# Output-projection weights: gating and hi/lo split moved into the background generator and staged through DRAM

A Trainium2 kernel in Tile, reviewed for correctness before it was run.

## The reference

~~~python
import jax, jax.numpy as jnp
from jax import lax
import numpy as np
D_MODEL = 1024
BATCH = 1
SEQ = 1024
DEPTH = 1
MIX_A = D_MODEL // 2
MIX_B = D_MODEL - MIX_A
CHUNK = 128
A_GROUPS = 4
A_GROUP_DIM = MIX_A // A_GROUPS
B_HEAD_DIM = 64
B_HEADS = MIX_B // B_HEAD_DIM
LORA_W = 64
LORA_A = 64
LORA_G = 160
RWKV_COLS = 3 * MIX_B + LORA_W + LORA_A + LORA_G
IN_COLS = 2 * MIX_A + RWKV_COLS
FFN_HIDDEN = ((8 * D_MODEL + 3 * 256 - 1) // (3 * 256)) * 256
ALPHA = (2 * DEPTH) ** 0.25
BETA = (8 * DEPTH) ** -0.25
LN_EPS = 1e-5
GN_EPS = 64e-5
kernel_name = "hybrid_gmlp_rwkv7_deepnorm_adaln"
def layer_norm(x, g, b, eps=LN_EPS):
    xf = x.astype(jnp.float32)
    mu = jnp.mean(xf, axis=-1, keepdims=True)
    var = jnp.mean(jnp.square(xf - mu), axis=-1, keepdims=True)
    y = (xf - mu) * lax.rsqrt(var + eps)
    return (y * g.astype(jnp.float32) + b.astype(jnp.float32)).astype(x.dtype)
def token_shift(p):
    return jnp.pad(p, ((0, 0), (1, 0), (0, 0)))[:, :-1]
def gmlp_spatial_gating(pu, pv, ln_g, ln_b, w_s, b_s):
    B, S, _ = pu.shape
    nc = S // CHUNK
    u = jax.nn.gelu(pu)
    v = layer_norm(jax.nn.gelu(pv), ln_g, ln_b)
    vc = v.reshape(B, nc, CHUNK, A_GROUPS, A_GROUP_DIM)
    mask = jnp.tril(jnp.ones((CHUNK, CHUNK), dtype=w_s.dtype))
    s = jnp.einsum('gts,bnsgd->bntgd', w_s * mask, vc) + b_s.T[None, None, :, :, None]
    return u * s.reshape(B, S, MIX_A)
def _rwkv7_step(S, inp):
    r, w, k, v, a, b = inp
    sa = jnp.einsum('bhij,bhj->bhi', S, a)
    S = S * w[:, :, None, :] + sa[..., None] * b[:, :, None, :] + v[..., None] * k[:, :, None, :]
    y = jnp.einsum('bhij,bhj->bhi', S, r)
    return S, y
def rwkv7_time_mix(p, mu, w0, w_up, a0, a_up, g_up, k_k, k_a, r_k, lnx_g, lnx_b):
    B, S, _ = p.shape
    p = p + (token_shift(p) - p) * mu
    r, k, v = p[..., :MIX_B], p[..., MIX_B:2 * MIX_B], p[..., 2 * MIX_B:3 * MIX_B]
    o = 3 * MIX_B
    wd = p[..., o:o + LORA_W]
    ad = p[..., o + LORA_W:o + LORA_W + LORA_A]
    gd = p[..., o + LORA_W + LORA_A:]
    f32 = jnp.float32
    wlog = -jax.nn.softplus(-(w0 + jnp.tanh(wd) @ w_up).astype(f32)) - 0.5
    decay = jnp.exp(-jnp.exp(wlog))
    a = jax.nn.sigmoid((a0 + ad @ a_up).astype(f32))
    g = jax.nn.sigmoid(gd) @ g_up
    rf, kf, vf = r.astype(f32), k.astype(f32), v.astype(f32)
    heads = lambda t: t.reshape(B, S, B_HEADS, B_HEAD_DIM)
    kk = heads(kf * k_k.astype(f32))
    kk = kk / jnp.maximum(jnp.sqrt(jnp.sum(kk * kk, axis=-1, keepdims=True)), 1e-12)
    kf = kf * (1.0 + (a - 1.0) * k_a.astype(f32))
    rh, kh, vh, wh, ah = heads(rf), heads(kf), heads(vf), heads(decay), heads(a)
    xs = tuple(jnp.swapaxes(t, 0, 1) for t in (rh, wh, kh, vh, -kk, kk * ah))
    S0 = jnp.zeros((B, B_HEADS, B_HEAD_DIM, B_HEAD_DIM), f32)
    _, y = lax.scan(_rwkv7_step, S0, xs)
    y = jnp.swapaxes(y, 0, 1)
    mu_y = jnp.mean(y, axis=-1, keepdims=True)
    var_y = jnp.mean(jnp.square(y - mu_y), axis=-1, keepdims=True)
    y = ((y - mu_y) * lax.rsqrt(var_y + GN_EPS)).reshape(B, S, MIX_B)
    y = y * lnx_g.astype(f32) + lnx_b.astype(f32)
    bonus = jnp.sum(rh * kh * r_k.astype(f32), axis=-1, keepdims=True) * vh
    y = y + bonus.reshape(B, S, MIX_B)
    return (y * g.astype(f32)).astype(p.dtype)
def setup_inputs(seed: int = 0) -> dict:
    key = jax.random.key(seed)
    ks = jax.random.split(key, 32)
    L, D = DEPTH, D_MODEL
    f32 = jnp.float32
    nrm = lambda k, shape, s: jax.random.normal(k, shape, f32) * s
    return {
        "x": nrm(ks[0], (BATCH, SEQ, D), 1.0),
        "c": nrm(ks[1], (BATCH, D), 1.0),
        "emb_ln_g": 1.0 + nrm(ks[2], (D,), 0.05),
        "emb_ln_b": nrm(ks[3], (D,), 0.02),
        "w_ada": nrm(ks[4], (L, D, 6 * D), 0.5 * D ** -0.5),
        "b_ada": nrm(ks[5], (L, 6 * D), 0.02),
        "w_in": nrm(ks[6], (L, D, IN_COLS), D ** -0.5),
        "mu_shift": jax.random.uniform(ks[7], (L, RWKV_COLS), f32),
        "sg_ln_g": 1.0 + nrm(ks[8], (L, MIX_A), 0.05),
        "sg_ln_b": nrm(ks[9], (L, MIX_A), 0.02),
        "w_s": nrm(ks[10], (L, A_GROUPS, CHUNK, CHUNK), CHUNK ** -0.5),
        "b_s": 1.0 + nrm(ks[11], (L, A_GROUPS, CHUNK), 0.1),
        "w0": jax.random.uniform(ks[12], (L, MIX_B), f32, -6.0, 1.0),
        "w_up": nrm(ks[13], (L, LORA_W, MIX_B), LORA_W ** -0.5),
        "a0": nrm(ks[14], (L, MIX_B), 0.1),
        "a_up": nrm(ks[15], (L, LORA_A, MIX_B), LORA_A ** -0.5),
        "g_up": nrm(ks[16], (L, LORA_G, MIX_B), LORA_G ** -0.5),
        "k_k": 0.85 + nrm(ks[17], (L, MIX_B), 0.05),
        "k_a": 1.0 + nrm(ks[18], (L, MIX_B), 0.05),
        "r_k": nrm(ks[19], (L, B_HEADS, B_HEAD_DIM), 0.1),
        "lnx_g": 1.0 + nrm(ks[20], (L, MIX_B), 0.05),
        "lnx_b": nrm(ks[21], (L, MIX_B), 0.02),
        "w_out": nrm(ks[22], (L, D, D), BETA * D ** -0.5),
        "ln1_g": 1.0 + nrm(ks[23], (L, D), 0.05),
        "ln1_b": nrm(ks[24], (L, D), 0.02),
        "w_ffn_in": nrm(ks[25], (L, D, 2 * FFN_HIDDEN), D ** -0.5),
        "w_ffn_out": nrm(ks[26], (L, FFN_HIDDEN, D), BETA * FFN_HIDDEN ** -0.5),
        "ln2_g": 1.0 + nrm(ks[27], (L, D), 0.05),
        "ln2_b": nrm(ks[28], (L, D), 0.02),
    }
def reference(x, c, emb_ln_g, emb_ln_b, w_ada, b_ada, w_in, mu_shift, sg_ln_g, sg_ln_b, w_s, b_s,
              w0, w_up, a0, a_up, g_up, k_k, k_a, r_k, lnx_g, lnx_b, w_out, ln1_g, ln1_b,
              w_ffn_in, w_ffn_out, ln2_g, ln2_b):
    x = layer_norm(x, emb_ln_g, emb_ln_b)
    cs = jax.nn.silu(c)
    for l in range(DEPTH):
        mod = cs @ w_ada[l] + b_ada[l]
        sh1, sc1, gt1, sh2, sc2, gt2 = [m[:, None, :] for m in jnp.split(mod, 6, axis=-1)]
        h = x * (1.0 + sc1) + sh1
        p = h @ w_in[l]
        y_a = gmlp_spatial_gating(p[..., :MIX_A], p[..., MIX_A:2 * MIX_A],
                                  sg_ln_g[l], sg_ln_b[l], w_s[l], b_s[l])
        y_b = rwkv7_time_mix(p[..., 2 * MIX_A:], mu_shift[l], w0[l], w_up[l], a0[l], a_up[l],
                             g_up[l], k_k[l], k_a[l], r_k[l], lnx_g[l], lnx_b[l])
        mix = jnp.concatenate([y_a, y_b], axis=-1) @ w_out[l]
        x = layer_norm(ALPHA * x + gt1 * mix, ln1_g[l], ln1_b[l])
        h = x * (1.0 + sc2) + sh2
        gu = h @ w_ffn_in[l]
        f = (jax.nn.silu(gu[..., :FFN_HIDDEN]) * gu[..., FFN_HIDDEN:]) @ w_ffn_out[l]
        x = layer_norm(ALPHA * x + gt2 * f, ln2_g[l], ln2_b[l])
    return x
_drawn_inputs = setup_inputs
def setup_inputs(seed=0):
    import zlib
    import numpy as np
    out = dict(_drawn_inputs(seed))
    spreads = {}
    factors = {'emb_ln_b': 2.949,
     'b_ada': 4.681,
     'sg_ln_g': 29.054,
     'sg_ln_b': 64.0,
     'b_s': 6.948,
     'w_up': 8.0,
     'a0': 8.0,
     'a_up': 2.76,
     'k_k': 61.137,
     'k_a': 8.0,
     'r_k': 3.532,
     'lnx_g': 28.231,
     'lnx_b': 64.0,
     'ln1_b': 2.848,
     'ln2_b': 2.741}
    for name, (base, spread) in spreads.items():
        noise = np.random.default_rng([zlib.crc32(name.encode()), seed]).standard_normal(out[name].shape)
        drawn = base * np.exp(spread * noise) if base else spread * noise
        out[name] = __import__('jax').numpy.asarray(drawn.astype(out[name].dtype))
    for name, factor in factors.items():
        out[name] = (out[name] * factor).astype(out[name].dtype)
    return out
~~~

## The kernel before

This version passed the check below.

Parts that the change does not touch are left out, as marked.

~~~python
import math
from contextlib import ExitStack
import concourse.bass as bass
import concourse.tile as tile
from concourse import mybir
from concourse.masks import make_identity
from concourse._compat import with_exitstack
F32 = mybir.dt.float32
F32R = mybir.dt.float32r
F16 = mybir.dt.float16
AF = mybir.ActivationFunctionType
ALU = mybir.AluOpType
PSUM = bass.MemoryType.PSUM
DRAM = bass.MemoryType.DRAM
P = 128
S = 1024
D = 1024
NK = D // P
MIX = 512
FFN = 2816
NF = FFN // P
NH = NF // 2
ALPHA = 2.0 ** 0.25
LN_EPS = 1e-5
GN_EPS = 64e-5
KAPPA = math.exp(-0.5)
C = 64
TS = 1024.0
LAG = 24
FILL = 1
FILL2 = 3.6
FILLP = 3.25
LAGL = 24
FILL3 = 3.6
PJ0 = 11
NZ = 7
MIXN = 3
FILLM = 6
WABUF = 4
XBUF = 14
NA = 1
NBB = 2
HRI = 1
WLV = (0,)
NM = 3
NSML = 3
HLG = 9
NCOL = 3
RLATE = 10
MODC = 0.5
GDEL = 7
# ... lines 52 to 55 left out
EB = 0
H2V = (0, 1, 2, 3, 7)
A1G = (0, 2)
OM = ()
OS = ()
OY = 4
OA = 2
KO = (0, 1, 2, 4, 5, 6, 3, 7)
MB = (3, 3, 3, 3)
MP = 8
SD0 = 8
W4, W5 = 7, 5
GELU_A = math.sqrt(2.0 / math.pi)
GELU_B = math.sqrt(0.044715)
@with_exitstack
def kernel_body(ctx, tc, inp, out, dbg=None):
    nc = tc.nc
    dbg = dbg or {}
    V, A, G, T = nc.vector, nc.scalar, nc.gpsimd, nc.tensor
    def dump(name, ap, fn=None):
        if name in dbg:
            d = dbg[name]
            nc.sync.dma_start(fn(d) if fn else d, ap)
    def f(ap):
        return ap.bitcast(F32)
    const = ctx.enter_context(tc.tile_pool(name="const", bufs=1))
    dram = ctx.enter_context(tc.tile_pool(name="dram", bufs=1, space=DRAM))
    wp = ctx.enter_context(tc.tile_pool(name="wp", bufs=5))
    psA = ctx.enter_context(tc.tile_pool(name="psA", bufs=3, space=PSUM))
    psR = ctx.enter_context(tc.tile_pool(name="psR", bufs=5, space=PSUM))
    def pmm(name):
        return psA.tile([P, 512], F32, tag="mm", name=name)
    def pst(name):
        return psR.tile([P, 512], F32, tag="rk", name=name)
    actx = ExitStack()
    ca = actx.enter_context(tc.tile_pool(name="ca", bufs=1))
    y_dram = dram.tile([D, S], F32, name="y_dram")
    x1_dram = dram.tile([S, D], F32, name="x1_dram")
    g_dram = dram.tile([MIX, S], F32, name="g_dram")
    v_dram = dram.tile([S, MIX], F32, name="v_dram")
    w_dram = dram.tile([P, 4, 2, P], F32, name="w_dram")
    gt_dram = dram.tile([16, P], F32, name="gt_dram")
    def cst(shape, name, pool=None, dt=F32):
        return (pool or const).tile(shape, dt, tag=name, name=name)
    ident = cst([P, P], "ident")
    make_identity(nc, ident)
    ones1 = cst([P, 1], "ones1")
    G.memset(ones1, 1.0)
    nhalf = cst([P, 16], "nhalf")
    G.memset(nhalf, -0.5)
    hctx = ExitStack()
    wctx = ExitStack()
    with tc.using_default_side("right"):
        cst([P, 88], "gapr", ctx.enter_context(tc.tile_pool(name="gr", bufs=1)))
        hp = hctx.enter_context(tc.tile_pool(name="hp", bufs=1))
        agp = hctx.enter_context(tc.tile_pool(name="agp", bufs=1))
    hh = hp.tile([P, NK, S], F32R, tag="hh", name="hh")
    hl = hp.tile([P, NK, S], F32R, tag="hl", name="hl")
    ag, ab = (agp.tile([P, D], F32, tag=n, name=n) for n in ("ag", "ab"))
    ra = actx.enter_context(tc.tile_pool(name="ra", bufs=1))
# ... lines 116 to 119 left out
    lora = ra.tile([P, S], F32, tag="lora", name="lora")
    wup = ra.tile([P, MIX], F32, tag="wup", name="wup")
    rkv = actx.enter_context(tc.tile_pool(name="rkv", bufs=NZ))
    sctx = ExitStack()
    st = sctx.enter_context(tc.tile_pool(name="st", bufs=1))
    xs = []
    for t in range(8):
        x = st.tile([P, D], F32, tag="x", name=f"x{t}", bufs=XBUF)
        if t < 4:
            nc.sync.dma_start(x, inp["x"][0, t * P:(t + 1) * P, :])
        xs.append(x)
    stg = cst([P, P], "stg", st)
# ... lines 132 to 134 left out
    stg2 = cst([48, P], "stg2", st)
    nc.scalar.dma_start(stg2, inp["b_ada"][0].rearrange("(r w) -> r w", w=P))
    bada = cst([P, 48], "bada")
    stc = cst([8, P], "stc", st)
    nc.scalar.dma_start(stc, inp["c"][0].rearrange("(r w) -> r w", w=P))
    vecs = [("eg", inp["emb_ln_g"]), ("eb", inp["emb_ln_b"])]
    vecs += [("g1", inp["ln1_g"][0]), ("b1", inp["ln1_b"][0]), ("mu", inp["mu_shift"][0][0:1792]),
             ("mut", inp["mu_shift"][0][1792:1824]), ("mu1", inp["mu_shift"][0][1792:1824]), ("mu2", inp["mu_shift"][0][1792:1824]), ("sgg", inp["sg_ln_g"][0]), ("sgb", inp["sg_ln_b"][0]),
             ("w0", inp["w0"][0]), ("a0", inp["a0"][0]), ("k_k", inp["k_k"][0]), ("k_a", inp["k_a"][0]),
             ("r_k", inp["r_k"][0].rearrange("h d -> (h d)")), ("lxg", inp["lnx_g"][0]), ("lxb", inp["lnx_b"][0])]
    loads = []
    for i, (n, ap) in enumerate(vecs):
# ... lines 147 to 168 left out
    s1c, b1c, s2c, b2c = (cst([P, NK], n) for n in ("s1c", "b1c", "s2c", "b2c"))
    modc = cst([P, 48], "modc")
    csl = cst([P, 8], "csl")
    rst, nmr = cst([P, 8], "rst"), cst([P, 8], "nmr")
    def ln_stats(pool, src, n, eps, rstd, nmean, tag, pin=lambda i: i):
        st = pool.tile([P, n // 512, 6], F32, tag=tag + "st", name=tag + "st")
        for i in range(n // 512):
            pin(V.bn_stats(out=st[:, i, :], in_=src[:, i * 512:(i + 1) * 512]))
        mv = pool.tile([P, 2], F32, tag=tag + "mv", name=tag + "mv")
        pin(V.bn_aggr(out=mv, in_=st))
        ve = pool.tile([P, 1], F32, tag=tag + "ve", name=tag + "ve")
# ... lines 180 to 182 left out
    def wload(src, n):
        wr = wp.tile([P, NK, n], F32, tag="w", name="wr")
        nc.sync.dma_start(wr, src.rearrange("(k p) n -> p k n", p=P))
        return wr
    def wsplit(wr, eng=V, alloc=None):
        shape = [int(s) for s in wr.shape]
        alloc = alloc or (lambda name: wp.tile(shape, F32R, tag="w", name=name))
        wh = alloc("wh")
        A.activation(wh, wr, AF.Copy)
        wl = alloc("wl")
        eng.tensor_tensor(out=wl, in0=wr, in1=f(wh), op=ALU.subtract)
        return wh, wl
    def mm_ws(w, xh, xl, m, alloc, name="mm", res=None):
# ... lines 196 to 207 left out
    def drain(gen):
        while True:
            try:
                next(gen)
            except StopIteration as e:
                return e.value
    w_in = inp["w_in"][0]
    w_ada = inp["w_ada"][0]
    def ada(b, pool):
        acc = pool.tile([P, 1024], F32, tag="acc", name="acc", bufs=2)
        for k in range(NK):
            wa = pool.tile([P, 1024], F32, tag="wa", name="wa", bufs=WABUF)
            nc.sync.dma_start(wa.rearrange("p (j n) -> p j n", j=2),
                              w_ada[k * P:(k + 1) * P, 0:2048].rearrange("p (j n) -> p j n", j=4)[:, b:4:2, :])
            if k == 0:
                i = V.tensor_scalar(out=acc, in0=wa, scalar1=csl[:, 0:1], scalar2=None, op0=ALU.mult)
            else:
                i = V.scalar_tensor_tensor(out=acc, in0=wa, scalar=csl[:, k:k + 1], in1=acc, op0=ALU.mult, op1=ALU.add)
            if b:
                tc.keep_in_program_order(i)
            yield 2
        pm = pst("pm")
        for j in range(8):
            T.matmul(pm[:, j:j + 1], acc[:, j * P:(j + 1) * P], ones1, start=True, stop=True)
        m = modc.rearrange("p (j x) -> p j x", x=4)[:, b:4:2, :]
        i = V.tensor_tensor(out=m, in0=pm[:, 0:8].rearrange("p (j x) -> p j x", x=4),
                        in1=bada.rearrange("p (j x) -> p j x", x=4)[:, b:4:2, :], op=ALU.add)
# ... lines 235 to 239 left out
    with sctx:
        pc = pst("pc")
        T.transpose(pc[:, 0:8], stc, ident[0:8, 0:8])
        ct = st.tile([P, 8], F32, tag="ct", name="ct")
        V.tensor_copy(ct, pc[:, 0:8])
# ... lines 245 to 247 left out
        def hrs(hf):
# ... lines 249 to 251 left out
            hr[hf] = [st.tile([P, 2, 512], F32, tag="x", name=f"hr{hf}{k}", bufs=XBUF) for k in range(4)]
            for k in range(NK):
                pt = (pmm if hf and k % 2 else pst)("pt")
                for t in range(4):
                    T.transpose(pt[:, t * P:(t + 1) * P], xs[hf * 4 + t][:, k * P:(k + 1) * P], ident)
                if k % 4:
                    A.activation(hr[hf][k // 2][:, k % 2, :], pt, AF.Copy)
# ... lines 259 to 262 left out
        inx = lambda name: st.tile([P, NK, P], F32R, tag="x", name=name, bufs=XBUF)
        mods = [ada(b, st) for b in range(2)]
        for k in range(NK):
# ... lines 266 to 268 left out
            for dst, src in loads[0:NSML]:
                nc.sync.dma_start(dst, src)
            del loads[0:NSML]
            if k == 3:
                hrs(0)
        for t in range(4, 8):
            nc.sync.dma_start(xs[t], inp["x"][0, t * P:(t + 1) * P, :])
        pc = pst("pc")
        T.transpose(pc[:, 0:P], stg, ident)
        V.tensor_copy(cols, pc[:, 0:P])
        pc = pst("pc")
        T.transpose(pc[:, 0:48], stg2, ident[0:48, 0:48])
        V.tensor_copy(bada, pc[:, 0:48])
        wfirst.append((wload(w_in[:, 2688:2816], P), P))
        wr = wp.tile([P, NK, 96], F32, tag="w", name="wr")
        for i in range(3):
            nc.sync.dma_start(wr[:, :, 32 * i:32 * i + 32], w_in[:, 2816:2848].rearrange("(k p) n -> p k n", p=P))
        wfirst.append((wr, 96))
        wfirst = [(wsplit(w, V if i in WLV else G, None if i else inx), m) for i, (w, m) in enumerate(wfirst)]
        pfirst = [[None, None] for _ in range(3)]
        def some(i, hf, k0, k1):
# ... lines 290 to 293 left out
            for k in range(k0, k1):
                T.matmul(ps, wh[:, k, 0:m], hh[:, k, cs], start=(k == 0), stop=False)
                T.matmul(ps, wh[:, k, 0:m], hl[:, k, cs], start=False, stop=False)
                T.matmul(ps, wl[:, k, 0:m], hh[:, k, cs], start=False, stop=(k == NK - 1))
        def makeh(b, hf, g=None, n0=0):
            for k in range(4 * b, 4 * b + 4):
                cs, hk = slice(hf * 512, hf * 512 + 512), hr[hf][k // 2][:, k % 2, :]
                A.activation(hh[:, k, cs], hk, AF.Identity, bias=b1c[:, k:k + 1], scale=s1c[:, k:k + 1])
                late = [G.tensor_scalar(out=hk, in0=hk, scalar1=s1c[:, k:k + 1], scalar2=b1c[:, k:k + 1],
                                        op0=ALU.mult, op1=ALU.add),
                        (G if k % 4 == HLG else V).tensor_tensor(out=hl[:, k, cs], in0=hk, in1=f(hh)[:, k, cs], op=ALU.subtract)]
                if g and k % 4 >= n0:
                    tc.keep_in_program_order(late[1])
# ... lines 307 to 333 left out
        with masks:
            i64 = cst([P, C], "i64", ca)
            G.tensor_tensor(out=i64, in0=ident[:, 0:64], in1=ident[:, 64:128], op=ALU.add)
            G.memset(bo, 0.0)
            G.memset(bo[0:64, 0:64], 1.0)
# ... lines 339 to 343 left out
            G.tensor_scalar(out=cen, in0=bo, scalar1=-1.0 / 64, scalar2=None, op0=ALU.mult)
            G.tensor_tensor(out=cen, in0=cen, in1=ident, op=ALU.add)
            msk = cst([P, P], "msk", st)
            G.memset(msk, 1.0)
            LV = (1, 2, 4, 8, 16, 32)
# ... lines 349 to 386 left out
        def sx(shape, name, dt=F32):
            return st.tile(shape, dt, tag="x", name=name, bufs=XBUF)
# ... lines 389 to 394 left out
        def shift(pp, z0, z1, m, mi):
            mu, om = cl("mu", mi), omu[:, mi:mi + 1]
            bd = ra.tile([P, 1], F32, tag="bd", name="bd", bufs=2)
# ... lines 398 to 421 left out
        for q in range(4):
            for hf in range(2):
# ... lines 424 to 429 left out
                go = st.tile([P, 512], F32, tag="go", name="go", bufs=2)
                A.activation(go, pg, AF.Copy)
                nc.scalar.dma_start(g_dram[qs, ts], go)
        wsr = st.tile([P, 4, P], F32, tag="wsr", name="wsr")
# ... lines 434 to 436 left out
        wsT = st.tile([P, 4, P], F32, tag="wsT", name="wsT")
        cgd = st.tile([P, 4, P], F32, tag="cgd", name="cgd")
# ... lines 439 to 442 left out
        one2 = st.tile([P, P], F32, tag="one2", name="one2")
# ... lines 444 to 446 left out
        bsr = st.tile([P, 4, P], F32, tag="bsr", name="bsr")
# ... lines 448 to 456 left out
    rw = mctx.enter_context(tc.tile_pool(name="rw", bufs=1))
    T1, T2 = (rw.tile([P, 4, 2, P], F16, tag=n, name=n) for n in ("T1", "T2"))
    for tt in (T1, T2):
        G.memset(tt, 0.0)
    def rt(n, tag, name=None, shape=None, bufs=None, dt=F32):
        return rw.tile(shape or [P, n], dt, tag=tag, name=name or tag, bufs=bufs)
    def proj(q, res):
        for i, nm in enumerate("rkv"):
            c0 = 1024 + i * 512 + q * P
            pp = yield from mm_ws(wsplit(wload(w_in[:, c0:c0 + P], P)), hh, hl, P, pmm)
            z0 = rkv.tile([P, 512], F32, tag="z", name=f"{nm}{q}a")
            z1 = rkv.tile([P, 512], F32, tag="z", name=f"{nm}{q}b")
# ... lines 469 to 473 left out
    def rwkv(q, hf, zr, zk, zv, carry):
        def rs(shape, tag, name=None, dt=F32, bufs=2):
            return rw.tile(shape, dt, tag=tag, name=name or tag, bufs=bufs)
# ... lines 477 to 526 left out
        AR = rs([P, 2, 8, C], "AR")
# ... lines 528 to 530 left out
        BK = rt(0, "BK", shape=[P, 4, 4, C])
# ... lines 532 to 547 left out
        AW = rt(0, "AW", shape=[P, 4, 2, P])
        SB = rs([P, 4, 2, 2, 3 * C], "SB")
        UV = rs([P, 4, 2, 2, C], "UV")
# ... lines 551 to 611 left out
        for e, (pp, _) in enumerate(half):
            V.tensor_tensor(out=T2[pp, :, :, e * C:e * C + C], in0=SB[pp, :, e, :, 0:C],
                            in1=T1[pp, :, :, e * C:e * C + C], op=ALU.subtract)
        def diag(fn):
            for t in range(4):
# ... lines 617 to 622 left out
        Y = v16("Y")
        V.tensor_tensor(out=v8(Y), in0=ps.rearrange("p (x j) -> p x j", j=C), in1=bc(lm[1], 8, C), op=ALU.mult)
        G.tensor_tensor(out=v8(Y), in0=v8(Y), in1=bc(i16, 8, C), op=ALU.add)
        Z = v16("Z")
        for e, (pp, _) in enumerate(half):
            G.tensor_tensor(out=Z[pp], in0=T1[pp, :, :, e * C:e * C + C],
                            in1=lmT[pp].unsqueeze(1).unsqueeze(1).to_broadcast([C, 4, 2, C]), op=ALU.mult)
        G.tensor_tensor(out=v8(Z), in0=v8(Z), in1=bc(i16, 8, C), op=ALU.add)
        for m in LV[1:]:
# ... lines 632 to 636 left out
            Q = q16("Q")
# ... lines 638 to 642 left out
            if m == LV[-1]:
                Ym = q16("Ym")
                V.tensor_tensor(out=v8(Ym), in0=v8(Yn), in1=bc(i16, 8, C), op=ALU.subtract)
            o = mm8(pst("z"), Q, Z)
            Zn = v16("Z")
            V.tensor_tensor(out=v8(Zn), in0=o, in1=v8(Z), op=ALU.add)
            Y, Z = Yn, Zn
# ... lines 650 to 656 left out
        E = q16("E")
# ... lines 658 to 662 left out
        W = q16("W")
# ... lines 664 to 672 left out
        Z = rt(0, "Zf", "Zf", [P, 4, 2, C])
# ... lines 674 to 684 left out
        AU = rt(0, "AU", shape=[P, 4, 2, C])
# ... lines 686 to 700 left out
        RH = rt(0, "RH", "RH", [P, 4, 2, C])
# ... lines 702 to 721 left out
        V.tensor_tensor(out=Hc.rearrange("p t e j -> p (t e) j"), in0=c64(ps),
                        in1=pC.unsqueeze(2).to_broadcast([P, 8, C]), op=ALU.mult)
        ysb = rt(512, "t1", "ysb")
        A.activation(ysb, yp, AF.Copy)
        G1, RH, Hc = (a.rearrange("p t e j -> p (t e) j") for a in (G1, RH, Hc))
        yield
        gg = rt(512, "AU", "gg")
        nc.sync.dma_start(gg, g_dram[qs, ts])
        ST = rt(0, "ST", shape=[P, 9, C])
        first = hf == 0
        if not first:
            G.tensor_copy(ST[:, 0, :], carry)
        for c in range(8):
# ... lines 735 to 766 left out
        nb = rt(0, "t3", "nb", shape=[P, 4, P])
        A.activation(nb.rearrange("p t (h j) -> p (t h) j", h=2), g8.unsqueeze(2).to_broadcast([P, 8, C]), AF.Copy)
        for _ in range(E3):
            yield
        ps = pst("pvb")
        for t in range(4):
            T.transpose(ps[:, t * P:(t + 1) * P], nb[:, t, :], ident)
        V.scalar_tensor_tensor(out=ysb, in0=ysb, scalar=cl("lxg", q), in1=ps, op0=ALU.mult, op1=ALU.mult)
        V.scalar_tensor_tensor(out=ysb, in0=ysb, scalar=cl("lxb", q), in1=bn, op0=ALU.add, op1=ALU.add)
        V.tensor_tensor(out=ysb, in0=ysb, in1=gg, op=ALU.mult)
        nc.sync.dma_start(y_dram[MIX + q * P:MIX + (q + 1) * P, ts], ysb)
    def gelu2(ps, dst):
        s = dst
# ... lines 780 to 783 left out
    def projg(c0):
        res = []
        pp = yield from mm_ws(wsplit(wload(w_in[:, c0:c0 + P], P)), hh, hl, P, pmm)
        for ps in pp:
            z = gm.tile([P, 512], F32, tag="gz", name="gz", bufs=2)
# ... lines 789 to 791 left out
    def late(c0, tail, side=iter(())):
        run = None
        for g in range(4):
            gen, i, zz = projg(c0 + g * P), 0, None
            while True:
# ... lines 797 to 803 left out
                if g == 3 and i >= SD0 and i % 2 == 0:
                    w = next(side, None)
                    if w:
                        yield w
                if run and i >= GDEL and next(run, None) is not None:
                    yield 1
            if run:
                yield from run
            run = tail(g, zz)
        yield from run
    def gmlp_v():
        def tail(g, zz):
            for tp in range(2):
                ps = pst("vt")
                for t in range(4):
                    T.transpose(ps[:, t * P:(t + 1) * P], zz[tp][:, t * P:(t + 1) * P], ident)
                vs = gm.tile([P, 4, P], F32, tag="gs", name="vs", bufs=2)
                A.activation(vs, ps.rearrange("p (t d) -> p t d", t=4), AF.Copy)
                for t in range(4):
                    V.bn_stats(out=vst[:, 4 * tp + t, g, :], in_=vs[:, t, :])
                nc.sync.dma_start(v_dram[tp * 512:tp * 512 + 512, g * P:(g + 1) * P].rearrange("(t p) d -> p t d", p=P), vs)
                yield 1
        yield from late(512, tail)
        for t in range(8):
            V.bn_aggr(out=vmv[:, t, :], in_=vst[:, t, :, :])
# ... lines 829 to 831 left out
    def gmlp_u():
        def tail(g, zz):
            ws = gm.tile([P, 2, P], F32, tag="ws", name="ws")
            nc.sync.dma_start(ws, w_dram[:, g, :, :])
            for tp in range(2):
                vt = gm.tile([P, 4, P], F32, tag="gs", name="vt", bufs=2)
                nc.sync.dma_start(vt, v_dram[tp * 512:tp * 512 + 512, g * P:(g + 1) * P].rearrange("(t p) d -> p t d", p=P))
                for t in range(4):
                    i = 4 * tp + t
# ... lines 841 to 846 left out
                V.scalar_tensor_tensor(out=so, in0=ps.rearrange("p (t w) -> p t w", t=4), scalar=hsg[:, g:g + 1],
                                       in1=bc(ws[:, 1, :], 4, P), op0=ALU.mult, op1=ALU.add)
                so2 = so.rearrange("p t w -> p (t w)")
                G.tensor_tensor(out=so2, in0=so2, in1=zz[tp], op=ALU.mult)
                nc.sync.dma_start(y_dram[g * P:(g + 1) * P, tp * 512:tp * 512 + 512], so2)
                if g == 3 and tp:
                    skipfirst()
                yield 3
        yield from late(0, tail, out_a())
    def modrest():
        for j in range(16, 48, 4):
            acc = gm.tile([P, 512], F32, tag="acc", name="acc")
            for k in range(0, NK, 2):
                wa = wp.tile([P, 2, 512], F32, tag="w", name="wa2")
                nc.sync.dma_start(wa, w_ada[k * P:(k + 2) * P, j * P:(j + 4) * P].rearrange("(k p) n -> p k n", p=P))
                for i in range(2):
                    if k + i == 0:
                        V.tensor_scalar(out=acc, in0=wa[:, 0, :], scalar1=csl[:, 0:1], scalar2=None, op0=ALU.mult)
                    else:
                        V.scalar_tensor_tensor(out=acc, in0=wa[:, i, :], scalar=csl[:, k + i:k + i + 1], in1=acc,
                                               op0=ALU.mult, op1=ALU.add)
                yield MODC
            pm = pst("pm")
            for i in range(4):
                T.matmul(pm[:, i:i + 1], acc[:, i * P:(i + 1) * P], ones1, start=True, stop=True)
            V.tensor_tensor(out=modc[:, j:j + 4], in0=pm[:, 0:4], in1=bada[:, j:j + 4], op=ALU.add)
        V.scalar_tensor_tensor(out=s2c, in0=modc[:, 32:40], scalar=1.0, in1=cl("g1", 0, 8), op0=ALU.add, op1=ALU.mult)
        V.scalar_tensor_tensor(out=b2c, in0=modc[:, 32:40], scalar=1.0, in1=cl("b1", 0, 8), op0=ALU.add, op1=ALU.mult)
        V.tensor_tensor(out=b2c, in0=b2c, in1=modc[:, 24:32], op=ALU.add)
        for i, j in ((0, 16), (1, 40)):
            pg = pst("pg")
            T.transpose(pg[0:8, 0:P], modc[:, j:j + 8], ident)
            gr = wp.tile([8, P], F32, tag="w", name="gr")
            V.tensor_copy(gr, pg[0:8, 0:P])
            G.dma_start(gt_dram[i * 8:i * 8 + 8, :], gr)
    def outk(t, k):
        i = KO.index(k)
        o, c = i % 4 * 2, i // 4 * 512
        return t[:, o:o + 2, c:c + 512]
    def out_w(k):
        if not gt1:
            gt1.append(wp.tile([P, D], F32, tag="w", name="gt1"))
            nc.gpsimd.dma_start(gt1[0], gt_dram[0:8, :].rearrange("r w -> (r w)").unsqueeze(0).to_broadcast([P, D]))
        wr = wp.tile([P, D], F32, tag="w", name="wor")
        nc.sync.dma_start(wr, inp["w_out"][0, k * P:(k + 1) * P, :])
        V.tensor_tensor(out=wr, in0=wr, in1=gt1[0], op=ALU.mult)
        w2 = wr.rearrange("p (n w) -> p n w", n=2)
        A.activation(outk(hh, k), w2, AF.Copy)
        V.tensor_tensor(out=outk(hl, k), in0=w2, in1=f(outk(hh, k)), op=ALU.subtract)
    def out_a():
        for k in KO[0:4]:
            out_w(k)
            yield OA
        m0.append(mixout(0))
        next(m0[0])
    def out_b():
        for i, k in enumerate(KO[4:]):
            out_w(k)
            yield OY
            for _ in range(MB[i]):
                yield next(m0[0])
    def mixout(t, wide=None):
        tsl = slice(t * P, (t + 1) * P)
# ... lines 910 to 913 left out
        elif t > 3:
            yh, yl = (bl[0].tile([P, NK, P], F32R, tag=n, name=n) for n in ("yh", "yl"))
            ya, yr = (bl[0].tile([P, 4, P], F32, tag="yr", name="yr") for _ in range(2))
        else:
            ya, yr = (rkv.tile([P, 4, P], F32, tag="z", name="yr") for _ in range(2))
            yh, yl = ([rkv.tile([P, 4, P], F32R, tag="z", name=n) for _ in range(2)] for n in ("yh", "yl"))
        def rows(y, k0, k1):
            return y[:, k0:k1, :] if t > 3 else y[k0 // 4][:, k0 % 4:(k1 - 1) % 4 + 1, :]
        def part(k0, k1, yr):
            nc.sync.dma_start(yr, src[:, k0:k1, :])
            A.activation(rows(yh, k0, k1), yr, AF.Copy)
            V.tensor_tensor(out=rows(yl, k0, k1), in0=yr, in1=f(rows(yh, k0, k1)), op=ALU.subtract)
        if t:
            part(0, 4, ya)
# ... lines 928 to 933 left out
        for n, i in [(n, i) for kr in ((0, 4), (4, 6), (6, 7), (7, 8)) for n in range(2) for i in range(*kr)]:
# ... lines 935 to 938 left out
                part(NK - 1, NK, yr[:, 3:4, :])
                if t == 4:
                    yield 0
            ps = pss[n]
            T.matmul(ps, rows(yh, k, k + 1)[:, 0, :], outk(hh, k)[:, n, :], start=(i == 0), stop=False)
            T.matmul(ps, rows(yh, k, k + 1)[:, 0, :], outk(hl, k)[:, n, :], start=False, stop=False)
            T.matmul(ps, rows(yl, k, k + 1)[:, 0, :], outk(hh, k)[:, n, :], start=False, stop=(k == NK - 1))
            yield 3
        return pss
    bl, gt1, m0 = [], [], []
    early, x4 = [], []
    m4 = []
    rsa, nma = cst([P, 8], "rsa"), cst([P, 8], "nma")
    def rowload(dst, n):
        nc.sync.dma_start(dst, inp[n].unsqueeze(0).to_broadcast([P, D]))
    def skip(t, x, second):
        nc.sync.dma_start(x, inp["x"][0, t * P:(t + 1) * P, :])
        tc.keep_in_program_order(A.activation(x, x, AF.Identity, bias=nma[:, t:t + 1], scale=rsa[:, t:t + 1]))
        for n, e in ((0, G), (1, second)):
# ... lines 958 to 960 left out
    def norm1(pool, t, x, sk, mo, pin=lambda i: i, mid=()):
# ... lines 962 to 964 left out
        rr = pool.tile([P, 2], F32, tag="rr1", name="rr1")
# ... lines 966 to 968 left out
        pin(A.activation(x, x, AF.Identity, bias=rr[:, 1:2], scale=rr[:, 0:1]))
        nc.sync.dma_start(x1_dram[t * P:(t + 1) * P, :], x)
    rowload(ag, "emb_ln_g")
    rowload(ab, "emb_ln_b")
# ... lines 973 to 975 left out
    def skipfirst():
        sb = rw.tile([P, 3, D], F32, tag="SB", name="rows", bufs=2)
        sk.extend([sb[:, 0, :], sb[:, 1, :], sb[:, 2, :]])
        skip(0, sk[0], G)
    def mixfirst():
        sk.append(rw.tile([P, D], F32, tag="AR", name="xAR", bufs=2))
        nxt = m0[0]
        for t in range(4):
            r = wp.tile([P, D], F32, tag="w", name="mr")
            if t == 3:
                x4.append(wp.tile([P, D], F32, tag="w", name="x4"))
# ... lines 987 to 993 left out
            if t < 3:
                nxt = mixout(t + 1)
                next(nxt)
            pss = yield from cur
            norm1(rw, t, r, sk[t], pss)
            early.append(r)
        gmx.close()
        with tc.using_default_side("right"):
            bl.append(wctx.enter_context(tc.tile_pool(name="bl", bufs=1)))
# ... lines 1003 to 1005 left out
    def mix(a, b, n):
        i = 0
        for w in a:
            yield w
            i += 1
            if i % n == 0:
                w = next(b, None)
                if w is not None:
                    yield w
        yield from b
    def chain(*g):
        for x in g:
            yield from x
    z = [[] for _ in range(4)]
    carry = [rt(C, "carry", f"carry{q}", bufs=2) for q in range(4)]
    batch = lambda b: rwkv(b // 2, b % 2, *z[b // 2], carry[b // 2])
    class Fill:
# ... lines 1023 to 1025 left out
        def give(self, n):
            self.got -= n
            while self.gens and self.got < 0:
                try:
                    self.got += next(self.gens[0])
                except StopIteration:
                    self.gens.pop(0)
        def rest(self):
            while self.gens:
                drain(self.gens.pop(0))
            self.got = 0
    def step(g):
# ... lines 1038 to 1044 left out
    gm = gmx.enter_context(tc.tile_pool(name="gm", bufs=1))
    vst = gm.tile([P, 8, 4, 6], F32, tag="vst", name="vst")
    vmv = gm.tile([P, 8, 2], F32, tag="vmv", name="vmv")
    vrs, vnm = (gm.tile([P, 8], F32, tag=n, name=n) for n in ("vrs", "vnm"))
    cst([P, 48], "gapg", gm)
    fill = Fill(mix(chain(gmlp_v(), gmlp_u()), modrest(), MIXN))
    pj = Fill()
    live, nxt, age, rnd = [], 0, LAG, 0
    started = 0
    while live or nxt < 8:
        if nxt < 8 and len(live) < 2 and (not live or age >= (LAGL if nxt == 7 else LAG)):
            if nxt % 2 == 0 and nxt:
                pj.rest()
# ... lines 1058 to 1060 left out
        if nxt % 2 == 1 and nxt < 7 and age == PJ0:
            pj = Fill(proj(nxt // 2 + 1, z[nxt // 2 + 1]))
        done = nxt == 8 and not pj.gens and not fill.gens
        if done and started == 0:
            started = 1
            fill = Fill(out_b())
        if nxt == 8 and len(live) == 1 and started < 2:
            pj.rest()
            fill.rest()
            if not started:
                fill = Fill(out_b())
                fill.rest()
# ... lines 1073 to 1082 left out
    actx.close()
    dump("y", y_dram); dump("modc", modc)
    fctx = ExitStack()
    fi = ExitStack()
    early_fo = fctx.enter_context(tc.tile_pool(name="pre", bufs=1)).tile([P, 2, 512], F32, tag="fo", name="fo")
    ap = fi.enter_context(tc.tile_pool(name="ap", bufs=1))
    w4 = fi.enter_context(tc.tile_pool(name="w4", bufs=W4))
    w5 = fi.enter_context(tc.tile_pool(name="w5", bufs=W5))
    sp = fi.enter_context(tc.tile_pool(name="sp", bufs=4))
    a1h, a1l = (ap.tile([P, NK, 512], F32R, tag=n, name=n) for n in ("a1h", "a1l"))
    q_dram = [[dram.tile([min(2, NH - k), P, 1024], F32, name=f"q{j}_{k}")
# ... lines 1094 to 1097 left out
    def pair4(name):
        return w4.tile([P, 2, 512], F32R, tag="w4", name=name)
    keep = tc.keep_in_program_order
    def w5t(name):
        return w5.tile([P, 2, 512], F32R, tag="w5", name=name)
    def comb(src, name, t=None):
        t = pair4(name) if t is None else t
        v = [t[:, i, :].rearrange("p (k n) -> p k n", n=P) for i in range(2)]
        pin(A.activation(v[0], src, AF.Copy))
        pin(V.tensor_tensor(out=v[1], in0=src, in1=f(v[0]), op=ALU.subtract))
        return t
    def tmp(name):
        return ft.tile([P, 512], F32, tag="tmp", name=name, bufs=8)
    def tsub(o, a, b):
        return pin(V.tensor_tensor(out=o, in0=a, in1=b, op=ALU.subtract))
    def tsum(a, b, e):
        t = sp.tile([P, 4, P], F32, tag="ts", name="ts")
        pin(e.tensor_tensor(out=t, in0=a, in1=b, op=ALU.subtract))
        return t
    def part(j, o, src):
        sl = slice(j * P, (j + 1) * P)
        pin(A.activation(a2h[:, o:o + 4, sl], src, AF.Copy))
        yield
        pin(V.tensor_tensor(out=a2l[:, o:o + 4, sl], in0=src, in1=f(a2h)[:, o:o + 4, sl], op=ALU.subtract))
    def parts(o, src):
        for j in range(4):
            drain(part(j, o, src(j)))
    w_fi = inp["w_ffn_in"][0]
    w_fo = inp["w_ffn_out"][0]
    O1, O2, O3, O4, O22, OS1, OS2 = 0, 4, 0, 4, 8, 12, 16
    order = [kk + NH * i for kk in range(NH) for i in range(2)]
    QA11, QA12, QS1, QS2, QA22, QS3, QS4 = range(7)
    class Col:
        def __init__(self, m, wu=False):
# ... lines 1132 to 1134 left out
            self.pool = None
            wg = self.load(0)
            self.g0, self.g1 = wg[:, 0:4, :], wg[:, 4:8, :]
            if wu:
                self.wu = self.load(FFN)
        def load(self, o):
            return wload(w_fi[:, o + self.m * P:o + (self.m + 1) * P], P)
        def comb(self, src):
            return comb(src, "wc", self.pool.tile([P, 2, 512], F32R, tag="w5", name="wc") if self.pool else None)
        def prod(self, ps, w, h, l, o, more=False):
            for k in range(4):
                ks = slice(k * P, (k + 1) * P)
                T.matmul(ps, w[:, 0, ks], h[:, o + k, :], start=k == 0 and not more, stop=False, skip_group_check=more)
                T.matmul(ps, w[:, 0, ks], l[:, o + k, :], start=False, stop=False, skip_group_check=more)
                T.matmul(ps, w[:, 1, ks], h[:, o + k, :], start=False, stop=k == 3, skip_group_check=more)
# ... lines 1150 to 1167 left out
        def rest0(self, c1, c2, c3):
# ... lines 1169 to 1191 left out
            c1.w7 = comb(c1.t3, "wc")
            self.gate()
        def rest(self, prev, nxt, make):
            b = self.b
# ... lines 1196 to 1238 left out
        def value(self):
            self.f1 = tmp("u4")
            pin(A.activation(self.f1, self.b, AF.Copy))
            pin(V.tensor_tensor(out=self.f1, in0=self.e, in1=self.f1, op=ALU.add))
        def gate(self):
            pin(V.tensor_tensor(out=self.sg, in0=self.b, in1=self.sg, op=ALU.mult))
            self.f0 = self.sg
# ... lines 1246 to 1251 left out
    with ExitStack() as bctx:
        bp = bctx.enter_context(tc.tile_pool(name="bp", bufs=2))
        xs = x4 + [bp.tile([P, D], F32, tag="x", name="xb", bufs=3) for t in range(3)]
        ys = [[p.tile([P, NK, P], dt, tag=n, name="yw") for dt in (F32R, F32R, F32)]
# ... lines 1256 to 1260 left out
        s2 = [sp.tile([P, 4, P], F32, tag="s2", name="s2") for j in range(4)]
# ... lines 1262 to 1269 left out
        def feat(t, x):
            p, n = (w4, "w4") if t < 5 else (w5, "w5")
            r = p.tile([P, NK, P], F32, tag=n, name="h2r")
# ... lines 1273 to 1329 left out
        with tc.using_default_side("right"):
            aq = fi.enter_context(tc.tile_pool(name="aq", bufs=1))
        a2h, a2l = (aq.tile([P, 20, 512], F32R, tag=n, name=n) for n in ("a2h", "a2l"))
# ... lines 1333 to 1361 left out
    ft = fi.enter_context(tc.tile_pool(name="ft", bufs=1))
# ... lines 1363 to 1365 left out
    def split2(pool, tag, src, name, t=None):
        if t is None:
            t = pool.tile([P, 2, 512], F32R, tag=tag, name=name)
# ... lines 1369 to 1377 left out
    class Put:
        def __init__(self, j, kk, t):
            self.j, self.kk, self.t = j, kk, t
            self.q = w5.tile([P, 2, 512], F32R, tag="w5", name="qp")
# ... lines 1382 to 1432 left out
    def wtile(name, dt=F32R):
        return wp.tile([P, 2, 512], dt, tag="w", name=name)
    fps = [qload(wtile("fp"), QA11, i, nc.scalar) for i in range(3)]
    fi.close()
    with ExitStack() as octx:
        ob = octx.enter_context(tc.tile_pool(name="ob", bufs=1))
        B11 = ob.tile([P, NH, 512], F32, tag="b11", name="b11")
        ahead = [(fps[i], split2(ob, "s", early_fo[:, i, :], "ws", ob.tile([P, 2, 512], F32R, tag="s", name="ws", bufs=2)))
                 for i in range(2)]
        ring = octx.enter_context(tc.tile_pool(name="ring", bufs=4))
        nring = [0]
        def rtile(name):
            nring[0] += 1
            return (ring if nring[0] % 3 else ob).tile([P, 2, 512], F32R, tag="s", name=name, bufs=4 if nring[0] % 3 else 2)
        op = octx.enter_context(tc.tile_pool(name="op", bufs=1))
        R = [op.tile([P, D], F32, tag=f"r{t}", name=f"r{t}") for t in range(8)]
        gt2, lg, lb = (op.tile([P, D], F32, tag=n, name=n) for n in ("gt2", "lg", "lb"))
        s1, s5 = (op.tile([P, 4, 512], F32, tag=n, name=n) for n in ("s1", "s5"))
        cst([P, 752], "gapo", op)
        bw = octx.enter_context(tc.tile_pool(name="bw", bufs=1))
        B12, B21, B22 = (bw.tile([P, NH, 512], F32, tag=n, name=n) for n in ("b12", "b21", "b22"))
# ... lines 1454 to 1457 left out
        def stile(name):
            return bw.tile([P, 4, 512], F32, tag="s", name=name)
        st2 = op.tile([P, 8, 2, 6], F32, tag="st2", name="st2")
# ... lines 1461 to 1464 left out
        def product(q, w, pss, more=False, pre=None, tail=0, done=None, every=2, ahead=(), dq=nc.sync, now=False):
# ... lines 1466 to 1472 left out
            for kk in range(NH):
# ... lines 1474 to 1483 left out
                else:
                    fs = fps.pop(0) if fps else qload(wtile("fp") if kk < NH - tail + 5 else rtile("fp"), q, kk, dq)
                    if kk == NH - tail:
                        wt = [p.tile([P, 5, 2, 512], F32R, tag=n, name="wt") for p, n in ((ob, "b11"), (bw, "b12"))]
# ... lines 1488 to 1512 left out
        def norm2(t):
            r2 = R[t]
            mv = op.tile([P, 2], F32, tag="omv", name="omv", bufs=2)
            V.bn_aggr(out=mv, in_=st2[:, t, :, :])
            ve = op.tile([P, 1], F32, tag="ove", name="ove", bufs=2)
            V.tensor_scalar(out=ve, in0=mv[:, 1:2], scalar1=LN_EPS, scalar2=None, op0=ALU.add)
            rr = op.tile([P, 1], F32, tag="orr", name="orr", bufs=2)
# ... lines 1520 to 1539 left out
        def temp():
            return op.tile([P, 512], F32, tag="v", name="v", bufs=2)
# ... lines 1542 to 1637 left out
_INS = ['x', 'c', 'emb_ln_g', 'emb_ln_b', 'w_ada', 'b_ada', 'w_in', 'mu_shift', 'sg_ln_g', 'sg_ln_b', 'w_s', 'b_s',
        'w0', 'w_up', 'a0', 'a_up', 'g_up', 'k_k', 'k_a', 'r_k', 'lnx_g', 'lnx_b', 'w_out', 'ln1_g', 'ln1_b',
        'w_ffn_in', 'w_ffn_out', 'ln2_g', 'ln2_b']
_OUTS = [((1, 1024, 1024), 'float32')]
def kernel(**inputs):
# ... lines 1643 to 1649 left out
    for name in _INS:
        a = _np.ascontiguousarray(inputs[name])
        arrays[f"in_{name}_dram"] = a
        args[name] = nc.dram_tensor(f"in_{name}_dram", a.shape, _mybir.dt.from_np(a.dtype), kind="ExternalInput").ap()
    outs = []
    for i, (shape, dtype) in enumerate(_OUTS):
        dt = _mybir.dt.from_np(_np.dtype(dtype))
        outs.append(nc.dram_tensor(f"out_{i}_dram", shape, dt, kind="ExternalOutput").ap())
# ... lines 1658 to 1662 left out
~~~

## The change

The gated output-projection weights, `w_out` times `gt1`, are prepared earlier, in the slack of the background generator `modrest`, so that the tail of the mixing phase no longer spends Vector and Scalar time on them. As soon as the first gate is known at `j == 20`, `gated_w` multiplies eight chunks of `w_out` by the gate, splits each into float32r high and low parts and stores both in `wg_dram`. `out_w` then becomes four plain DMAs that drop the finished parts into the freed halves of `hh` and `hl`.

~~~diff
--- before.py
+++ after.py
@@ -94,8 +94,9 @@
     g_dram = dram.tile([MIX, S], F32, name="g_dram")
     v_dram = dram.tile([S, MIX], F32, name="v_dram")
     w_dram = dram.tile([P, 4, 2, P], F32, name="w_dram")
     gt_dram = dram.tile([16, P], F32, name="gt_dram")
+    wg_dram = [[[dram.tile([P, 2, 512], F32, name=f"wg{x}{n}{i}") for i in range(4)] for n in range(2)] for x in range(2)]
     def cst(shape, name, pool=None, dt=F32):
         return (pool or const).tile(shape, dt, tag=name, name=name)
     ident = cst([P, P], "ident")
     make_identity(nc, ident)
@@ -852,8 +853,31 @@
                 if g == 3 and tp:
                     skipfirst()
                 yield 3
         yield from late(0, tail, out_a())
+    def gate(i, j):
+        pg = pst("pg")
+        T.transpose(pg[0:8, 0:P], modc[:, j:j + 8], ident)
+        gr = wp.tile([8, P], F32, tag="w", name="gr")
+        V.tensor_copy(gr, pg[0:8, 0:P])
+        G.dma_start(gt_dram[i * 8:i * 8 + 8, :], gr)
+    def gated_w(n, i):
+        gh = gm.tile([P, 512], F32, tag="acc", name="gh")
+        nc.gpsimd.dma_start(gh, gt_dram[4 * n:4 * n + 4, :].rearrange("r w -> (r w)").unsqueeze(0).to_broadcast([P, 512]))
+        wg = wp.tile([P, 2, 512], F32, tag="w", name="wg")
+        nc.sync.dma_start(wg, inp["w_out"][0, 2 * i * P:(2 * i + 2) * P, n * 512:n * 512 + 512]
+                          .rearrange("(k p) n -> p k n", p=P))
+        yield MODC
+        for k in range(2):
+            G.tensor_tensor(out=wg[:, k, :], in0=wg[:, k, :], in1=gh, op=ALU.mult)
+        yield MODC
+        hi = wp.tile([P, 2, 512], F32R, tag="w", name="wgh")
+        A.activation(hi, wg, AF.Copy)
+        V.tensor_tensor(out=wg.bitcast(F32R), in0=wg, in1=f(hi), op=ALU.subtract)
+        yield MODC
+        nc.sync.dma_start(wg_dram[0][n][i], f(hi))
+        nc.sync.dma_start(wg_dram[1][n][i], wg)
+    chunks = [(n, i) for n in range(2) for i in range(4)]
     def modrest():
         for j in range(16, 48, 4):
             acc = gm.tile([P, 512], F32, tag="acc", name="acc")
             for k in range(0, NK, 2):
@@ -869,31 +893,24 @@
             pm = pst("pm")
             for i in range(4):
                 T.matmul(pm[:, i:i + 1], acc[:, i * P:(i + 1) * P], ones1, start=True, stop=True)
             V.tensor_tensor(out=modc[:, j:j + 4], in0=pm[:, 0:4], in1=bada[:, j:j + 4], op=ALU.add)
+            if j == 20:
+                gate(0, 16)
+            for _ in range(0 if j < 24 else 1 if j < 40 else 2):
+                yield from gated_w(*chunks.pop(0))
         V.scalar_tensor_tensor(out=s2c, in0=modc[:, 32:40], scalar=1.0, in1=cl("g1", 0, 8), op0=ALU.add, op1=ALU.mult)
         V.scalar_tensor_tensor(out=b2c, in0=modc[:, 32:40], scalar=1.0, in1=cl("b1", 0, 8), op0=ALU.add, op1=ALU.mult)
         V.tensor_tensor(out=b2c, in0=b2c, in1=modc[:, 24:32], op=ALU.add)
-        for i, j in ((0, 16), (1, 40)):
-            pg = pst("pg")
-            T.transpose(pg[0:8, 0:P], modc[:, j:j + 8], ident)
-            gr = wp.tile([8, P], F32, tag="w", name="gr")
-            V.tensor_copy(gr, pg[0:8, 0:P])
-            G.dma_start(gt_dram[i * 8:i * 8 + 8, :], gr)
+        gate(1, 40)
     def outk(t, k):
         i = KO.index(k)
         o, c = i % 4 * 2, i // 4 * 512
         return t[:, o:o + 2, c:c + 512]
     def out_w(k):
-        if not gt1:
-            gt1.append(wp.tile([P, D], F32, tag="w", name="gt1"))
-            nc.gpsimd.dma_start(gt1[0], gt_dram[0:8, :].rearrange("r w -> (r w)").unsqueeze(0).to_broadcast([P, D]))
-        wr = wp.tile([P, D], F32, tag="w", name="wor")
-        nc.sync.dma_start(wr, inp["w_out"][0, k * P:(k + 1) * P, :])
-        V.tensor_tensor(out=wr, in0=wr, in1=gt1[0], op=ALU.mult)
-        w2 = wr.rearrange("p (n w) -> p n w", n=2)
-        A.activation(outk(hh, k), w2, AF.Copy)
-        V.tensor_tensor(out=outk(hl, k), in0=w2, in1=f(outk(hh, k)), op=ALU.subtract)
+        for t, d in zip((hh, hl), wg_dram):
+            for n in range(2):
+                nc.sync.dma_start(f(outk(t, k))[:, n, :], d[n][k // 2][:, k % 2, :])
     def out_a():
         for k in KO[0:4]:
             out_w(k)
             yield OA
@@ -944,9 +961,9 @@
             T.matmul(ps, rows(yh, k, k + 1)[:, 0, :], outk(hl, k)[:, n, :], start=False, stop=False)
             T.matmul(ps, rows(yl, k, k + 1)[:, 0, :], outk(hh, k)[:, n, :], start=False, stop=(k == NK - 1))
             yield 3
         return pss
-    bl, gt1, m0 = [], [], []
+    bl, m0 = [], []
     early, x4 = [], []
     m4 = []
     rsa, nma = cst([P, 8], "rsa"), cst([P, 8], "nma")
     def rowload(dst, n):
~~~

## The check

The check is the build for the chip, then a run in the instruction-level simulator with its race detector on. The run must end, and the outputs must be finite and agree with the reference within bounds. The ways it can end:

A. it passes
B. a data race: two accesses to the same memory (SBUF, PSUM or DRAM) that nothing orders, a PSUM bank conflict among them
C. a semaphore race: a wait that different increments can meet, or an increment or clear that is not ordered with a wait and can change what the wait sees
D. deadlock or hang: instructions wait on each other for ever, whether the build finds the cycle, the simulator stops, or the run times out
E. NaN or inf turns up in an output or on the way
F. wrong values: finite, but they differ from the reference by more than the check allows
G. a read of memory that was never written or still holds another tile's data, or an access out of bounds
H. the build refuses the kernel: no space, an operand or instruction that the hardware rules do not allow, or a check of the builder such as low-precision accumulation
I. the chip stops the program with an error

## The review, before the run

**Producer against consumer of `wg_dram` (least trusted).** The stores are issued by `modrest`. The loads are issued by `out_w`, called from `out_a`, which is the side generator of `gmlp_u`. Tile can order a load after a store only if the code issues the store first. That issue order is fixed by `mix(chain(gmlp_v(), gmlp_u()), modrest(), MIXN)`: one `modrest` step per three yields of the gmlp chain, and `MIXN = 3` is unchanged.

*Yields of the chain.* `mm_ws` is partly hidden. `SD0 = 8` must mean that half 0 of `hh` is consumed after 8 yields. `out_a` needs five calls at even i (8 to 16), so each `projg` gives 16 yields.
- `gmlp_v`: 4×16 plus 4 tails of 2, which is 72.
- `gmlp_u` groups 0 to 2: 48, plus two tails of 2, which is 52.
- Group 3 up to i = 8: 8, plus one tail step at i = 7, which is 9.
- The first side call comes after 133 yields, so after 44 `modrest` steps.

*Steps of `modrest`.* There were 32 yields, and `gate(0, ...)` ran on step 33, safely before 44. `gated_w` adds 3 yields for each of 8 chunks, giving 56. A chunk's stores come after its third yield, so on the following step:
- (0,0) on step 16, (0,1) on 23, (0,2) on 30, (0,3) on 37.
- (1,0) on step 44, (1,1) on 47, (1,2) on 54, (1,3) on 57.

*Loads.* `out_w` reads both n halves of pair `k // 2`, for `KO[0:4]` = 0, 1, 2, 4.
- k = 0 at 133 yields, step 44: needs (1,0), which is just there.
- k = 1 reads the same pair and is safe.
- k = 2 at 140 yields, step 46: needs (1,1), which is stored on step 47.
- k = 4 at 143 yields, step 47: needs (1,2), which is stored on step 54.

The k = 4 load is seven steps early, about 21 chain yields. A few hidden yields in a tail would not close that gap. These loads therefore read DRAM tiles that nothing has written. The later store is ordered only as a write after the read. Unwritten bytes go into `hh` and `hl` and then into the `mixout` matmuls. `out_b` starts only once `fill.gens` is empty, so its four k are safe.

**Slots of `wp` (5).** Previously `modrest` held no `w` tile across a yield. Now `wg` lives across three. A projection pair in flight (2) plus another `wr`, `wh`, `wl` (3) plus `wg` makes 6. `hi` comes later in tag order, so `wg` cannot free itself first. With `psA` at 3 banks, a cycle is possible if `pj` takes two banks while gmlp is still in half 0. This is a second risk, and it would show at build time.

**`gm` tag "acc" (1 buffer).** `acc` is finished by its matmuls before `gh` is written, and `gh` is finished before the next `acc`. Safe.

**`gt_dram`.** `gate(0, 16)` runs after `modc[:, 20:24]` is filled, and `gh` loads rows 4n to 4n+4 afterwards. Safe.

**Layout.** `wg_dram[x][n][i][:, k % 2, :]` matches `outk(t, k)[:, n, :]`; both are [128, 512]. Safe.

**Dtypes.** `f(...)` on the DMA destination avoids a cast. The low part is rounded through `wg.bitcast(F32R)`, in place at the same addresses. Safe.

**Reuse of `hh`/`hl`.** Half 0 is overwritten only from i = 8, after its matmuls have been issued, and Tile orders the DMA write behind those reads. Safe.

**Engines.** GpSimd touches only SBUF in `gated_w`. The PSUM copy in `gate` is on Vector. Safe.

**DRAM tiles.** Each has its own name, like the existing `q_dram` tiles. Safe.

**Numerics.** Same product and split as before.

Chances: A 11%, B 1%, C 1%, D 12%, E 18%, F 2%, G 50%, H 4%, I 1%.

Forecast: G.

## The result

The version produced NaN or inf.

~~~text
NonfiniteError: wg011_83 has 65536 nan elements, 100%
~~~

## The repair

A later version passed the same check. Against the failing version:

~~~diff
--- before.py
+++ after.py
@@ -861,52 +861,57 @@
         V.tensor_copy(gr, pg[0:8, 0:P])
         G.dma_start(gt_dram[i * 8:i * 8 + 8, :], gr)
     def gated_w(n, i):
         gh = gm.tile([P, 512], F32, tag="acc", name="gh")
         nc.gpsimd.dma_start(gh, gt_dram[4 * n:4 * n + 4, :].rearrange("r w -> (r w)").unsqueeze(0).to_broadcast([P, 512]))
         wg = wp.tile([P, 2, 512], F32, tag="w", name="wg")
         nc.sync.dma_start(wg, inp["w_out"][0, 2 * i * P:(2 * i + 2) * P, n * 512:n * 512 + 512]
                           .rearrange("(k p) n -> p k n", p=P))
         yield MODC
+        while stores:
+            stores.pop()()
         for k in range(2):
             G.tensor_tensor(out=wg[:, k, :], in0=wg[:, k, :], in1=gh, op=ALU.mult)
         yield MODC
         hi = wp.tile([P, 2, 512], F32R, tag="w", name="wgh")
         A.activation(hi, wg, AF.Copy)
         V.tensor_tensor(out=wg.bitcast(F32R), in0=wg, in1=f(hi), op=ALU.subtract)
-        yield MODC
-        nc.sync.dma_start(wg_dram[0][n][i], f(hi))
-        nc.sync.dma_start(wg_dram[1][n][i], wg)
+        stores.append(lambda: (nc.sync.dma_start(wg_dram[0][n][i], f(hi)), nc.sync.dma_start(wg_dram[1][n][i], wg)))
+    stores = []
     chunks = [(n, i) for n in range(2) for i in range(4)]
     def modrest():
         for j in range(16, 48, 4):
             acc = gm.tile([P, 512], F32, tag="acc", name="acc")
             for k in range(0, NK, 2):
                 wa = wp.tile([P, 2, 512], F32, tag="w", name="wa2")
                 nc.sync.dma_start(wa, w_ada[k * P:(k + 2) * P, j * P:(j + 4) * P].rearrange("(k p) n -> p k n", p=P))
                 for i in range(2):
                     if k + i == 0:
                         V.tensor_scalar(out=acc, in0=wa[:, 0, :], scalar1=csl[:, 0:1], scalar2=None, op0=ALU.mult)
                     else:
                         V.scalar_tensor_tensor(out=acc, in0=wa[:, i, :], scalar=csl[:, k + i:k + i + 1], in1=acc,
                                                op0=ALU.mult, op1=ALU.add)
                 yield MODC
+                while stores:
+                    stores.pop()()
             pm = pst("pm")
             for i in range(4):
                 T.matmul(pm[:, i:i + 1], acc[:, i * P:(i + 1) * P], ones1, start=True, stop=True)
             V.tensor_tensor(out=modc[:, j:j + 4], in0=pm[:, 0:4], in1=bada[:, j:j + 4], op=ALU.add)
             if j == 20:
                 gate(0, 16)
-            for _ in range(0 if j < 24 else 1 if j < 40 else 2):
+            for _ in range(0 if j < 24 or j > 40 else 1 if j in (24, 40) else 2):
                 yield from gated_w(*chunks.pop(0))
         V.scalar_tensor_tensor(out=s2c, in0=modc[:, 32:40], scalar=1.0, in1=cl("g1", 0, 8), op0=ALU.add, op1=ALU.mult)
         V.scalar_tensor_tensor(out=b2c, in0=modc[:, 32:40], scalar=1.0, in1=cl("b1", 0, 8), op0=ALU.add, op1=ALU.mult)
         V.tensor_tensor(out=b2c, in0=b2c, in1=modc[:, 24:32], op=ALU.add)
+        while stores:
+            stores.pop()()
         gate(1, 40)
     def outk(t, k):
         i = KO.index(k)
         o, c = i % 4 * 2, i // 4 * 512
         return t[:, o:o + 2, c:c + 512]
     def out_w(k):
         for t, d in zip((hh, hl), wg_dram):
             for n in range(2):
                 nc.sync.dma_start(f(outk(t, k))[:, n, :], d[n][k // 2][:, k % 2, :])
~~~

## Which parts matter

Each of these was run through the same check:

- only the part of the repair at lines 876 to 878 (from `yield MODC`) of the failing version: produced NaN or inf, as before
- only the part of the repair at lines 899 to 899 (from `for _ in range(0 if j < 24 else 1 if j < 40 else 2):`) of the failing version: passed the check

## Why

**The fault.** Program order puts some loads of `wg_dram` before the stores that fill it. The load is in `out_w`:

`nc.sync.dma_start(f(outk(t, k))[:, n, :], d[n][k // 2][:, k % 2, :])`

The stores are the last lines of `gated_w`, run from `modrest`. `out_w` is called by `out_a`, inside `gmlp_u`. Only `mix(chain(gmlp_v(), gmlp_u()), modrest(), MIXN)` relates the two: one `modrest` step per three yields of the chain. Tile orders a load after a store only if the store was issued first in code. Here the load comes first, so the store is merely held behind it as a write after a read.

**Reading the message.** Names are `wg{x}{n}{i}`, so `wg011` is the high part, n = 1, i = 1. A load takes one half of a [128, 2, 512] tile: 128 × 512 = 65536 elements, the number reported, all NaN. `KO[0:4]` is 0, 1, 2, 4, and pair 1 is first read by k = 2. `out_w(2)` reads the high tiles first: `wg001`, already stored, then `wg011`. The simulator fills unwritten memory with NaN. The suffix `_83` is not explained by anything shown.

**The count.** `range(0 if j < 24 else 1 if j < 40 else 2)` stores (1,0) on `modrest` step 44, (1,1) on 47, (1,2) on 54 and (1,3) on 57. By the review's count of the partly hidden chain, k = 0 loads after step 44, k = 2 after 46 and k = 4 after 47. So `wg010` is just in time, `wg011` one step late and `wg012` seven steps late. That the tool names `wg011` agrees with this count.

**What removes it.** The new schedule, `0 if j < 24 or j > 40 else 1 if j in (24, 40) else 2`, still does eight chunks, but doubles up at j = 28, 32 and 36. With it alone and the three yields kept, (1,0) is stored on step 36, (1,1) on 43, (1,2) on 46 and (1,3) on 53. `out_a` needs the first three by 44, 46 and 47. The last pair is read only by k = 6 and 7 in `out_b`, which starts after `fill.gens` is empty. This part alone passed. It cures the fault for these yield counts, with one step of margin for k = 4; no line enforces the order.

**The other lines.** Deferring stores through `stores` is not needed for the check. With it and the new schedule, `gated_w` has two yields, and (1,2) is stored on step 40, so the margin for k = 4 grows to seven steps. The part at lines 876 to 878 alone failed, but it says little about deferral. It appends closures and contains none of the `while stores:` loops that issue them, so nothing is ever stored. Deferral with its pops under the old schedule is not run; by the same count (1,2) would be stored on step 48, one late for k = 4.

**Not settled.** Whether k = 4 also reads NaN in the failing version is not shown, since the run stopped at `wg011`. The exact yields of `mm_ws` and of part of `late` rest on inference, though the tile named and the passing part both fit it.

## On a chip

Yes: by the code, the loads would bring whatever bytes that DRAM held into `hh` and `hl`, and the `mixout` matmuls would use them as output weights, because the store is issued after the load. The NaN itself comes from the simulator's fill, so on a chip the result could be finite and wrong; no chip run is shown.

## The review in hindsight

The review found the cause and the first failing place. The deciding step was "k = 2 at 140 yields, step 46: needs (1,1), which is stored on step 47", and the tool named exactly that tile.

It chose G rather than E, at 50% against 18%. It had already concluded that the loads "read DRAM tiles that nothing has written". The remaining step was how this shows: the tiles are in DRAM, the simulator fills unwritten memory with NaN, and the first read is then caught as non-finite. That step was not taken.

It stressed k = 4, the widest gap, whereas the one-step miss at k = 2 comes first in code order and is what was reported.

The `wp` slot worry (12% on D) did not come about. The failing version built and ran as far as the NaN, and the version with only the schedule changed, which still holds `wg` across three yields, passed.

## What to carry to other kernels

When data passes through DRAM between two interleaved generators, count the yields on both sides and check that each store is issued in code before the load that needs it. Tile orders a load behind a store only if the store comes first in program order; otherwise it orders the store behind the load, and the load reads whatever the memory held before, here memory never written. Adding yields to a background generator moves every later side effect, so recount each consumer against the interleave ratio. When a part of a repair fails alone, check first that it is complete: a queue with nothing to empty it tests nothing.
